# A change to a kernel

A Trainium2 kernel in Tile. Each change is traced through the code before it is run; then its result is given, and at the end why.

## The inputs

From the reference program:

~~~python
D_MODEL = 1024
BATCH = 1
SEQ = 512
DEPTH = 1
DEC_BATCH = 1
DEC_SEQ = 256
PAST_LEN = 128
RWKV_HEADS = 8
RWKV_HEAD_DIM = 64
RWKV_WIDTH = RWKV_HEADS * RWKV_HEAD_DIM
DECAY_LORA = 64
ICLR_LORA = 64
GATE_LORA = 128
RET_HEADS = 4
RET_HEAD_DIM = 128
RET_WIDTH = RET_HEADS * RET_HEAD_DIM
RET_CHUNK = 128
ROPE_BASE = 10000.0
D_FF = 2816
RWKV_COLS = 3 * RWKV_WIDTH + DECAY_LORA + ICLR_LORA + GATE_LORA
RET_COLS = 4 * RET_WIDTH
IN_COLS = RWKV_COLS + RET_COLS + 2 * D_MODEL
ALPHA = (2.0 * DEPTH) ** 0.25
BETA = (8.0 * DEPTH) ** -0.25
LN_EPS = 1e-5
RWKV_GN_EPS = 64e-5
RET_GN_EPS = 1e-6
F32 = jnp.float32
kernel_name = 'hybrid_rwkv7_retention_macaron_encoder'
_first_inputs = setup_inputs
_narrow_inputs = setup_inputs
~~~

The reference program's inputs, by name, type and shape:

~~~text
x_prompt: float32 [1, 512, 1024]
x_sample: float32 [1, 256, 1024]
ffn1_up: float32 [1, 1024, 5632]
ffn1_down: float32 [1, 2816, 1024]
ln1_g: float32 [1, 1024]
ln1_b: float32 [1, 1024]
w_in: float32 [1, 1024, 5888]
shift_prev: float32 [1, 1792]
shift_next: float32 [1, 1792]
rwkv_w0: float32 [1, 2, 512]
rwkv_w2: float32 [1, 2, 64, 512]
rwkv_a0: float32 [1, 2, 512]
rwkv_a2: float32 [1, 2, 64, 512]
rwkv_g2: float32 [1, 128, 512]
rwkv_k_k: float32 [1, 512]
rwkv_k_a: float32 [1, 512]
rwkv_r_k: float32 [1, 8, 64]
rwkv_lnx_g: float32 [1, 512]
rwkv_lnx_b: float32 [1, 512]
w_branch_a: float32 [1, 512, 1024]
w_branch_b: float32 [1, 512, 1024]
w_out: float32 [1, 1024, 1024]
ln2_g: float32 [1, 1024]
ln2_b: float32 [1, 1024]
ffn2_up: float32 [1, 1024, 5632]
ffn2_down: float32 [1, 2816, 1024]
ln3_g: float32 [1, 1024]
ln3_b: float32 [1, 1024]
~~~

## The kernel

This version passes the check below.

~~~python
from contextlib import ExitStack
import numpy as np
import concourse.bass as bass
import concourse.tile as tile
from concourse import mybir
F32 = mybir.dt.float32
F32R = mybir.dt.float32r
BF16 = mybir.dt.bfloat16
AF = mybir.ActivationFunctionType
ALU = mybir.AluOpType
AX = mybir.AxisListType
PSUM = bass.MemoryType.PSUM
DRAM = bass.MemoryType.DRAM
P = 128
D = 1024
KT = D // P
TP, TS = 512, 256
T = TP + TS
SEGS = ((0, TP), (TP, T))
FF = 2816
NF = FF // P
W = 512
NFT = W // P
NH = 64
C = 64
NC = T // C
RH = 4
ALPHA = 2.0 ** 0.25
LN_EPS = 1e-5
KAPPA = float(np.exp(-0.5))
RET_OFF = 384
RET_W = RET_OFF + TP
V_LN = {1: 0, 2: 16, 3: 32}
V_SP, V_SN, V_W0, V_A0 = 48, 62, 76, 84
V_KK, V_KA, V_RK, V_LG, V_LB = 92, 96, 100, 104, 108
NV = 112
class Builder:
    def __init__(self, ctx, tc, I, O, dbg=None):
        self.tc, self.nc, self.I, self.O, self.dbg = tc, tc.nc, I, O, dbg or {}
        self.const = ctx.enter_context(tc.tile_pool(name="const", bufs=1))
        self.wp = ctx.enter_context(tc.tile_pool(name="wp", bufs=2))
        self.xp = ctx.enter_context(tc.tile_pool(name="xp", bufs=8))
        self.dram = ctx.enter_context(tc.tile_pool(name="dr", bufs=1, space=DRAM))
        self.bp = None
        self.n = 0
    def nm(self, s):
        self.n += 1
        return f"{s}{self.n}"
    def psum(self, ctx, **bufs):
        self.pb = bufs
        self.ps = ctx.enter_context(self.tc.tile_pool(name=self.nm("ps"), bufs=1, space=PSUM))
    def pool(self, ctx, name, bufs):
        return ctx.enter_context(self.tc.tile_pool(name=self.nm(name), bufs=bufs))
    def b3(self, s, pool=None):
        return (pool or self.bp).tile([P, T], F32, tag="b3", name=self.nm(s))
    def mmps(self):
        return self.ps.tile([P, T], F32, tag="mm", name=self.nm("mm"), bufs=self.pb["mm"])
    def bank(self, tag="pc"):
        return self.ps.tile([P, 512], F32, tag=tag, name=self.nm(tag), bufs=self.pb[tag])
    def small(self, w, x):
        out = []
        for a, b in SEGS:
            ps = self.bank()[:, :b - a]
            self.nc.tensor.matmul(ps, w, x[:, a:b], start=True, stop=True)
            out.append((a, b, ps))
        return out
    def dump(self, key, ap, dst=None):
        if key in self.dbg:
            self.nc.sync.dma_start(self.dbg[key] if dst is None else dst(self.dbg[key]), ap)
    def load(self, name, shape, pool=None):
        t = (pool or self.const).tile(shape, F32, name=self.nm(name))
        self.nc.sync.dma_start(t, self.I[name])
        return t
    def consts(self):
        nc = self.nc
        self.vec = vec = self.load("vec", [P, NV])
        self.eps = self.const.tile([P, 4], F32, name="eps")
        for i, v in enumerate((4 * LN_EPS, LN_EPS, 64e-5, 1e-6)):
            nc.vector.memset(self.eps[:, i:i + 1], v)
        self.ones = self.const.tile([P, P], F32, name="ones")
        nc.vector.memset(self.ones, 1.0 / D)
        self.onesd = self.const.tile([P, P], F32, name="onesd")
        nc.vector.memset(self.onesd, 1.0 / P)
        self.ident = self.load("ident", [P, P])
        self.bones = self.load("bones", [P, P])
        self.bmean = self.const.tile([P, P], F32, name="bmean")
        nc.scalar.mul(self.bmean, self.bones, 1.0 / NH)
        self.mask = self.load("mask", [P, 1, 2, C])
        self.flip = self.load("flip", [C, C])
        self.vm = self.const.tile([P, 14], F32, name="vm")
        nc.vector.tensor_tensor(out=self.vm, in0=vec[:, V_SP:V_SP + 14], in1=vec[:, V_SN:V_SN + 14], op=ALU.add)
        nc.vector.tensor_scalar(self.vm, self.vm, -1.0, 1.0, ALU.mult, ALU.add)
        self.ka1 = self.const.tile([P, 4], F32, name="ka1")
        nc.vector.tensor_scalar(self.ka1, vec[:, V_KA:V_KA + 4], -1.0, 1.0, ALU.mult, ALU.add)
        self.ka2 = self.const.tile([P, 4], F32, name="ka2")
        nc.vector.tensor_scalar(self.ka2, self.ka1, 2.0, None, ALU.mult)
    def vcol(self, i):
        return self.vec[:, i:i + 1]
    def wtile(self, src, dims):
        nc = self.nc
        n = dims[0] * dims[1]
        raw = self.wp.tile([P, D], F32, tag="wr", name=self.nm("wr"))[:, :n]
        hi = self.wp.tile([P, D], F32R, tag="wh", name=self.nm("wh"))[:, :n]
        lo = self.wp.tile([P, D], F32R, tag="wl", name=self.nm("wl"))[:, :n]
        nc.sync.dma_start(raw.rearrange("p (a b) -> p a b", b=dims[1]), src)
        nc.scalar.copy(hi, raw)
        nc.vector.tensor_tensor(out=lo, in0=raw, in1=hi.bitcast(F32), op=ALU.subtract)
        return tuple(t.rearrange("p (a b) -> p a b", b=dims[1]) for t in (hi, lo))
    def split(self, src, hi, lo):
        self.nc.scalar.copy(hi, src)
        self.nc.vector.tensor_tensor(out=lo, in0=src, in1=hi.bitcast(F32), op=ALU.subtract)
    def mm3(self, ps, wt, xs, segs=SEGS):
        wh, wl = wt
        n = len(xs)
        for k, (xh, xl) in enumerate(xs):
            for i, (w, x) in enumerate(((wh, xh), (wh, xl), (wl, xh))):
                for a, b in segs:
                    o = ps[a, b] if isinstance(ps, dict) else ps[:, a:b]
                    self.nc.tensor.matmul(o, w[:, k], x[:, a:b], start=(k == 0 and i == 0),
                                          stop=(k == n - 1 and i == 2))
    def mmf(self, ps, w, x, segs=SEGS):
        for a, b in segs:
            self.nc.tensor.matmul(ps[:, a:b], w, x[:, a:b], start=True, stop=True)
    def proj(self, i):
        ps = self.mmps()
        self.mm3(ps, self.wtile(self.I["w_in"][i], (KT, P)), self.xs)
        return ps
    def xpair(self):
        h = self.xp.tile([P, T], F32R, tag="xh", name=self.nm("xh"))
        l = self.xp.tile([P, T], F32R, tag="xl", name=self.nm("xl"))
        return h, l
    def rsqrt(self, p, eps, o, t):
        nc = self.nc
        nc.scalar.activation(o, p, AF.Ln, bias=eps)
        nc.scalar.activation(o, o, AF.Exp, scale=-0.5)
        nc.vector.tensor_tensor(out=t, in0=o, in1=o, op=ALU.mult)
        nc.vector.scalar_tensor_tensor(out=t, in0=p, scalar=eps, in1=t, op0=ALU.add, op1=ALU.mult)
        nc.vector.scalar_tensor_tensor(out=o, in0=t, scalar=3.0, in1=o, op0=ALU.subtract, op1=ALU.mult)
    def layer_norm(self, pool, z, idx, eps_i, xs, seg, out=None):
        nc = self.nc
        g0 = V_LN[idx]
        a, b = seg
        n = b - a
        t2 = lambda s: pool.tile([P, TP], F32, tag="ln" + s, name=self.nm("ln"))[:, :n]
        acc, rs, tmp = t2("a"), t2("r"), t2("t")
        nc.vector.tensor_tensor(out=acc, in0=z[0][:, a:b], in1=z[1][:, a:b], op=ALU.add)
        for k in range(2, KT):
            nc.vector.tensor_tensor(out=acc, in0=acc, in1=z[k][:, a:b], op=ALU.add)
        mean = self.bank()[:, :n]
        nc.tensor.matmul(mean, self.ones, acc, start=True, stop=True)
        acc2 = t2("a")
        for k in range(KT):
            nc.vector.tensor_tensor(out=z[k][:, a:b], in0=z[k][:, a:b], in1=mean, op=ALU.subtract)
            dst = t2("s") if k else acc2
            nc.scalar.activation(dst, z[k][:, a:b], AF.Square)
            if k:
                nc.vector.tensor_tensor(out=acc2, in0=acc2, in1=dst, op=ALU.add)
        var = self.bank()[:, :n]
        nc.tensor.matmul(var, self.ones, acc2, start=True, stop=True)
        self.rsqrt(var, self.eps[:, eps_i:eps_i + 1], rs, tmp)
        for k in range(KT):
            zk = z[k][:, a:b]
            nc.vector.scalar_tensor_tensor(out=zk, in0=zk, scalar=-0.5, in1=rs, op0=ALU.mult, op1=ALU.mult)
            nc.scalar.activation(zk, zk, AF.Identity, bias=self.vcol(g0 + 8 + k), scale=self.vcol(g0 + k))
            if xs is not None:
                self.split(zk, xs[k][0][:, a:b], xs[k][1][:, a:b])
            if out is not None:
                nc.sync.dma_start(out[:, k, a:b], zk)
    def ffn(self, z, xs, up, down, after):
        nc = self.nc
        chunks, j = [], 0
        for n in (8, 7, 7):
            chunks.append(list(range(j, j + n)))
            j += n
        with ExitStack() as ctx:
            hp = self.pool(ctx, "hp", 9)
            hs = {}
            def do_up(j):
                pg = self.mmps()
                self.mm3(pg, self.wtile(up[j, :, 0], (KT, P)), xs)
                s = self.b3("s")
                nc.scalar.activation(s, pg, AF.Silu)
                pu = self.mmps()
                self.mm3(pu, self.wtile(up[j, :, 1], (KT, P)), xs)
                nc.vector.tensor_tensor(out=s, in0=s, in1=pu, op=ALU.mult)
                h = hp.tile([P, T], F32R, tag="hh", name=self.nm("hh"))
                l = hp.tile([P, T], F32R, tag="hl", name=self.nm("hl"))
                self.split(s, h, l)
                hs[j] = (h, l)
            def do_down(ci, segs=SEGS):
                ch = chunks[ci]
                a, b = segs[0][0], segs[-1][1]
                for n in range(KT):
                    ps = self.mmps()
                    self.mm3(ps, self.wtile(down[n, :, ch[0]:ch[-1] + 1], (len(ch), P)), [hs[j] for j in ch], segs)
                    if ci == 0:
                        nc.vector.scalar_tensor_tensor(out=z[n], in0=z[n], scalar=2.0 * ALPHA, in1=ps,
                                                       op0=ALU.mult, op1=ALU.add)
                    else:
                        nc.vector.tensor_tensor(out=z[n][:, a:b], in0=z[n][:, a:b], in1=ps[:, a:b], op=ALU.add)
            for ci, ch in enumerate(chunks):
                for q, j in enumerate(ch):
                    do_up(j)
                    if q == 0 and ci:
                        do_down(ci - 1)
            for seg in SEGS:
                do_down(len(chunks) - 1, (seg,))
                after(seg)
    def rope(self, ps, hi, lo):
        nc = self.nc
        sw, t = self.b3("sw", self.rb), self.b3("rt", self.rb)
        nc.scalar.copy(sw[0:NH], ps[NH:P])
        nc.scalar.copy(sw[NH:P], ps[0:NH])
        for a, b in SEGS:
            nc.vector.tensor_tensor(out=t[:, a:b], in0=ps[:, a:b], in1=self.cos[:, :b - a], op=ALU.mult)
            nc.vector.tensor_tensor(out=sw[:, a:b], in0=sw[:, a:b], in1=self.sin[:, :b - a], op=ALU.mult)
        nc.vector.tensor_tensor(out=t, in0=t, in1=sw, op=ALU.add)
        self.split(t, hi, lo)
    def ret_pools(self, ctx):
        rp = self.rp = self.pool(ctx, "rp", 1)
        self.rb = self.pool(ctx, "rb", 3)
        self.cos = self.load("cos", [P, TP], rp)
        self.sin = self.load("sin", [P, TP], rp)
    def ret_values(self, hp):
        nc, I, rp = self.nc, self.I, self.rp
        vh = rp.tile([P, 6, 256], F32R, tag="vh", name=self.nm("vh"))
        vl = rp.tile([P, 6, 256], F32R, tag="vl", name=self.nm("vl"))
        pv = []
        ws = []
        for kh in range(2):
            i = 22 + 2 * hp
            src = I["w_in"][i:i + 2, :, 4 * kh:4 * kh + 4].rearrange("w p k c -> p w k c")
            raw = self.wp.tile([P, 2, 4, P], F32, tag="wr", name=self.nm("wr"))
            wh = self.wp.tile([P, 2, 4, P], F32R, tag="wh", name=self.nm("wh"))
            wl = self.wp.tile([P, 2, 4, P], F32R, tag="wl", name=self.nm("wl"))
            for w in range(2):
                nc.sync.dma_start(raw[:, w], src[:, w])
            self.split(raw, wh, wl)
            ws.append((wh, wl))
        for tt in range(6):
            if tt % 3 == 0:
                pv.append(self.mmps())
            dst = pv[tt // 3][:, (tt % 3) * 256:(tt % 3) * 256 + 256]
            ts = slice(tt * P, tt * P + P)
            for k in range(KT):
                xh, xl = self.xs[k]
                wh, wl = ws[k // 4]
                for q, (x, w) in enumerate(((xh, wh), (xh, wl), (xl, wh))):
                    nc.tensor.matmul(dst, x[:, ts], w[:, :, k % 4], start=(k == 0 and q == 0),
                                     stop=(k == KT - 1 and q == 2))
            if tt % 3 < 2:
                continue
            g = tt // 3
            v = self.b3("v", self.rb)
            nc.scalar.copy(v, pv[g])
            mu = rp.tile([P, 6, 1], F32, tag="mu", name=self.nm("mu"))
            v3 = v.rearrange("p (a e) -> p a e", e=P)
            nc.vector.tensor_reduce(out=mu, in_=v3, op=ALU.add, axis=AX.X)
            nc.vector.tensor_scalar(mu, mu, 1.0 / P, None, ALU.mult)
            nc.vector.tensor_tensor(out=v3, in0=v3, in1=mu.to_broadcast([P, 6, P]), op=ALU.subtract)
            sl = slice(3 * g, 3 * g + 3)
            self.split(v.rearrange("p (a e) -> p a e", e=256), vh[:, sl], vl[:, sl])
        self.rv = (vh, vl)
        yield
    def ret_seq(self, yd):
        nc, I, rp = self.nc, self.I, self.rp
        for h in range(RH):
            if h % 2 == 0:
                yield from self.ret_values(h // 2)
            hc = slice(h % 2 * P, h % 2 * P + P)
            vh, vl = (t[:, :, hc] for t in self.rv)
            qk = []
            for part in range(2):
                hi = rp.tile([P, T], F32R, tag=f"qh{part}", name=self.nm("qh"))
                lo = rp.tile([P, T], F32R, tag=f"ql{part}", name=self.nm("ql"))
                self.rope(self.proj(14 + 4 * part + h), hi, lo)
                qk.append((hi, lo))
                yield
            (qh, ql), (kh, kl) = qk
            G = rp.tile([P, RET_W], F32, tag="G", name=self.nm("G"))
            nc.sync.dma_start(G, I["ret"][h])
            sh = rp.tile([P, 5 * TP], F32R, tag="sh", name=self.nm("sh"))
            sl = rp.tile([P, 5 * TP], F32R, tag="sl", name=self.nm("sl"))
            at = lambda a, j, n: slice(4 * a + j * n, 4 * a + j * n + n)
            segs = lambda j: [(a, b) for a, b in SEGS if a + j * P < b]
            for j in range(TP // P):
                sp_ = self.mmps()
                for a, b in segs(j):
                    js = slice(a + j * P, a + j * P + P)
                    for q, (k, x) in enumerate(((kh, qh), (kh, ql), (kl, qh))):
                        nc.tensor.matmul(sp_[:, a:b], k[:, js], x[:, a:b], start=(q == 0), stop=(q == 2))
                s = self.b3("s", self.rb)
                g0 = RET_OFF - j * P
                for a, b in segs(j):
                    nc.vector.tensor_tensor(out=s[:, a:b], in0=sp_[:, a:b], in1=G[:, g0:g0 + b - a], op=ALU.mult)
                for a, b in segs(j):
                    sj = at(a, j, b - a)
                    self.split(s[:, a:b], sh[:, sj], sl[:, sj])
                yield
            gs = self.b3("gs", self.rb)
            nc.scalar.activation(gs, self.proj(26 + h), AF.Silu)
            op = self.mmps()
            for a, b in SEGS:
                nj = (b - a) // P
                for j in range(nj):
                    for q, (v, x) in enumerate(((vh, sh), (vh, sl), (vl, sh))):
                        nc.tensor.matmul(op[:, a:b], v[:, a // P + j], x[:, at(a, j, b - a)], start=(j == 0 and q == 0),
                                         stop=(j == nj - 1 and q == 2))
            rs, sq = self.b3("ors", self.rb), self.b3("osq", self.rb)
            nc.scalar.activation(sq, op, AF.Square)
            nc.vector.tensor_tensor(out=gs, in0=op, in1=gs, op=ALU.mult)
            for a, b, var in self.small(self.onesd, sq):
                self.rsqrt(var, self.eps[:, 3:4], rs[:, a:b], sq[:, a:b])
            nc.vector.scalar_tensor_tensor(out=rs, in0=gs, scalar=-0.5, in1=rs, op0=ALU.mult, op1=ALU.mult)
            nc.sync.dma_start(yd[h], rs)
            self.dump("yb", rs, lambda d: d[:, h])
            yield
    def shift(self, i, o):
        nc = self.nc
        ps = self.proj(i)
        nc.scalar.activation(o, ps, AF.Copy, scale=self.vm[:, i:i + 1])
        for a, b in SEGS:
            nc.vector.scalar_tensor_tensor(out=o[:, a + 1:b], in0=ps[:, a:b - 1], scalar=self.vcol(V_SP + i),
                                           in1=o[:, a + 1:b], op0=ALU.mult, op1=ALU.add)
            nc.vector.scalar_tensor_tensor(out=o[:, a:b - 1], in0=ps[:, a + 1:b], scalar=self.vcol(V_SN + i),
                                           in1=o[:, a:b - 1], op0=ALU.mult, op1=ALU.add)
        return o
    def prep(self, fill):
        nc = self.nc
        dt = lambda n, w: self.dram.tile([n, P, w], F32, name=self.nm("dd"))
        self.ard, self.kbd, self.vrd, self.ydd = dt(8, 2 * T), dt(8, 2 * T), dt(8, T), dt(8, T)
        self.bvd, self.ggd = dt(4, T), dt(4, T)
        self.pcs = self.const.tile([P, 2 * NFT, NC, 1], F32, name="pcs")
        pp = self.pp
        if True:
            lo = self.load("lora", [P, 2, W], pp)
            g2 = self.load("g2", [P, W], pp)
            self.reset = pp.tile([P, NC, C], BF16, name="reset")
            nc.vector.memset(self.reset, 1.0)
            nc.vector.memset(self.reset[:, :, 0:1], 0.0)
            lt = pp.tile([P, T], F32, name="lt")
            u = self.shift(12, self.t3("t"))
            nc.scalar.activation(lt[0:64], u[0:64], AF.Tanh)
            nc.scalar.copy(lt[64:P], u[64:P])
            sg = self.shift(13, self.t3("r"))
            nc.scalar.activation(sg, sg, AF.Sigmoid)
            for f in range(NFT):
                g = self.t3("e1")
                for a, b, ps in self.small(g2[:, f * P:f * P + P], sg):
                    nc.scalar.copy(g[:, a:b], ps)
                nc.sync.dma_start(self.ggd[f], g)
            for f in range(NFT):
                self.prep_f(f, lt, lo[:, :, f * P:f * P + P], fill)
            while fill():
                pass
    def t3(self, tag):
        bufs = {"k": 2, "r": 2, "e1": 2, "a": 3, "vc": 2}.get(tag, 1)
        return self.pp.tile([P, T], F32, tag=tag, name=self.nm(tag), bufs=bufs)
    def prep_f(self, f, lt, lo, fill):
        nc, pp = self.nc, self.pp
        ch = lambda t: t.rearrange("p (c t) -> p c t", t=C)
        k = self.shift(4 + f, self.t3("k"))
        fill()
        kk, t, m = self.t3("kk"), self.t3("t"), self.t3("m")
        nc.scalar.activation(kk, k, AF.Copy, scale=self.vcol(V_KK + f))
        nc.scalar.activation(t, kk, AF.Square)
        for a, b, ss in self.small(self.bones, t):
            nc.vector.tensor_scalar(m[:, a:b], ss, 1e-24, 65536.0, ALU.max, ALU.mult)
        nc.scalar.activation(t, m, AF.Ln)
        nc.scalar.activation(t, t, AF.Exp, scale=-0.5)
        nc.vector.tensor_tensor(out=m, in0=m, in1=t, op=ALU.mult)
        nc.vector.tensor_tensor(out=m, in0=m, in1=t, op=ALU.mult)
        nc.vector.scalar_tensor_tensor(out=t, in0=m, scalar=3.0, in1=t, op0=ALU.subtract, op1=ALU.mult)
        nc.vector.scalar_tensor_tensor(out=kk, in0=kk, scalar=-128.0, in1=t, op0=ALU.mult, op1=ALU.mult)
        r = self.shift(f, self.t3("r"))
        fill()
        aa = []
        for d in range(2):
            u = 2 * f + d
            rev = (lambda t: t[:, ::-1]) if d else (lambda t: t)
            e2, e1 = self.t3("e2"), self.t3("e1")
            for p, q, zw in self.small(lo[0:64, d], lt[0:64]):
                nc.scalar.activation(e1[:, p:q], zw, AF.Sigmoid, bias=self.vcol(V_W0 + 4 * d + f))
            a = self.t3("a")
            for p, q, za in self.small(lo[64:P, d], lt[64:P]):
                nc.scalar.activation(a[:, p:q], za, AF.Sigmoid, bias=self.vcol(V_A0 + 4 * d + f))
            nc.vector.tensor_tensor_scan(e2, self.reset.rearrange("p c t -> p (c t)"), rev(e1), 0.0, ALU.mult, ALU.add)
            nc.scalar.activation(e1, e2, AF.Exp, scale=-KAPPA)
            nc.scalar.activation(e2, e2, AF.Exp, scale=KAPPA)
            aa.append(a)
            fill()
            ar = pp.tile([P, NC, 2, C], F32, tag="ar", name=self.nm("ar"))
            kb = pp.tile([P, NC, 2, C], F32, tag="kb", name=self.nm("kb"))
            e1c, e2c, kkc = ch(e1), ch(e2), ch(rev(kk))
            nc.scalar.copy(self.pcs[:, u], e1c[:, :, C - 1:C])
            nc.scalar.copy(ar[:, :, 1, 0:1], kkc[:, :, 0:1])
            nc.vector.tensor_tensor(out=ar[:, :, 1, 1:C], in0=kkc[:, :, 1:C], in1=e1c[:, :, 0:C - 1], op=ALU.mult)
            nc.vector.tensor_tensor(out=ar[:, :, 0], in0=ch(rev(r)), in1=e1c, op=ALU.mult)
            kt, bt, ac = kb[:, :, 0], kb[:, :, 1], ch(rev(a))
            nc.scalar.activation(kt, ac, AF.Identity, bias=self.ka1[:, f:f + 1], scale=self.vcol(V_KA + f))
            nc.vector.tensor_tensor(out=kt, in0=kt, in1=ch(rev(k)), op=ALU.mult)
            nc.vector.tensor_tensor(out=kt, in0=kt, in1=e2c, op=ALU.mult)
            nc.vector.tensor_tensor(out=bt, in0=ac, in1=kkc, op=ALU.mult)
            nc.vector.scalar_tensor_tensor(out=bt, in0=bt, scalar=-1.0, in1=e2c, op0=ALU.mult, op1=ALU.mult)
            nc.sync.dma_start(self.ard[u], ar.rearrange("p c a t -> p (c a t)"))
            nc.sync.dma_start(self.kbd[u], kb.rearrange("p c a t -> p (c a t)"))
            fill()
        v = self.shift(8 + f, self.t3("v"))
        fill()
        vc = self.t3("vc")
        for a, b, vmean in self.small(self.bmean, v):
            nc.vector.tensor_tensor(out=vc[:, a:b], in0=v[:, a:b], in1=vmean, op=ALU.subtract)
        nc.sync.dma_start(self.vrd[2 * f], vc)
        fill()
        vr = self.t3("vc")
        nc.scalar.copy(vr, vc[:, ::-1])
        nc.sync.dma_start(self.vrd[2 * f + 1], vr)
        q = aa[0]
        nc.vector.tensor_tensor(out=q, in0=q, in1=aa[1], op=ALU.add)
        nc.scalar.activation(q, q, AF.Identity, bias=self.ka2[:, f:f + 1], scale=self.vcol(V_KA + f))
        nc.vector.tensor_tensor(out=q, in0=q, in1=k, op=ALU.mult)
        nc.vector.scalar_tensor_tensor(out=q, in0=q, scalar=self.vcol(V_RK + f), in1=r, op0=ALU.mult, op1=ALU.mult)
        for a, b, bon in self.small(self.bones, q):
            nc.vector.tensor_tensor(out=v[:, a:b], in0=v[:, a:b], in1=bon, op=ALU.mult)
        nc.sync.dma_start(self.bvd[f], v)
    def gate(self, i, gd):
        t = self.sp.tile([P, T], F32, tag="gt", name=self.nm("gt"))
        wt = self.wtile(self.I["w_in"][30 + i], (KT, P))
        ps = {(a, b): self.bank("m1")[:, :b - a] for a, b in SEGS}
        self.mm3(ps, wt, self.xs)
        for (a, b), p in ps.items():
            self.nc.scalar.activation(t[:, a:b], p, AF.Sigmoid)
        self.nc.sync.dma_start(gd[i], t)
    def scan(self, gd):
        nc = self.nc
        with ExitStack() as ctx:
            self.sp = sp = self.pool(ctx, "sp", 2)
            self.sbd = {}
            for d in range(2):
                for q in range(2):
                    t = sp.tile([P, P], F32, name=self.nm("sbd"), bufs=1)
                    nc.gpsimd.memset(t, 0.0)
                    self.sbd[d, q] = t
            for f in range(NFT):
                self.pair(f)
            for i in range(2 * KT):
                self.gate(i, gd)
    def pair(self, f):
        sp = self.sp
        us = [self.load_unit(2 * f)]
        self.scores(*us[0])
        self.outer(*us[0])
        us.append(self.load_unit(2 * f + 1))
        self.scores(*us[1])
        x = self.invert_load([t[3] for t in us])
        self.outer(*us[1])
        self.invert(x)
        for d in range(2):
            self.join(d, us[d][3])
        for i in range(8):
            for d in range(2):
                ar, _, _, sc, vu = us[d]
                for q in range(2):
                    c0, n = ((4, 8), (0, 4))[q] if d else ((0, 8), (8, 4))[q]
                    if i < n:
                        self.step(d, q, i, c0 + i, i == n - 1, ar, sc, vu, self.pcs[:, 2 * f + d])
        for d in range(2):
            ar = us[d][0]
            yt = sp.tile([P, T], F32, tag="yt", name=self.nm("yt"), bufs=1)
            for a, b in SEGS:
                py = self.bank(f"st{d}")[:, :b - a]
                for c in range(a // C, b // C):
                    cd = NC - 1 - c if d else c
                    self.nc.tensor.transpose(py[:, c * C - a:c * C + C - a],
                                             ar[0:64, cd].rearrange("p a t -> p (a t)"),
                                             self.flip if d else self.ident[0:64, 0:64])
                self.nc.scalar.copy(yt[:, a:b], py)
            self.nc.sync.dma_start(self.ydd[2 * f + d], yt)
    def load_unit(self, u):
        nc, sp = self.nc, self.sp
        ar = sp.tile([P, NC, 2, C], F32, tag="ar", name=self.nm("ar"), bufs=3)
        kb = sp.tile([P, NC, 2, C], F32, tag="kb", name=self.nm("kb"), bufs=1)
        vr = sp.tile([P, T], F32, tag="vr", name=self.nm("vr"), bufs=1)
        nc.sync.dma_start(kb.rearrange("p c a t -> p (c a t)"), self.kbd[u])
        nc.sync.dma_start(ar.rearrange("p c a t -> p (c a t)"), self.ard[u])
        nc.sync.dma_start(vr, self.vrd[u])
        sc = sp.tile([P, NC, 2, 3, C], F32, tag="sc", name=self.nm("sc"), bufs=3)
        vu = sp.tile([P, NC, 2, C], F32, tag="vu", name=self.nm("vu"), bufs=3)
        return ar, kb, vr, sc, vu
    def scores(self, ar, kb, vr, sc, vu):
        nc = self.nc
        flat = lambda t: t.rearrange("p a t -> p (a t)")
        for g in range(3):
            cs = slice(4 * g, 4 * g + 4)
            pb = [self.bank().rearrange("p (c a s) -> p c a s", a=2, s=C) for _ in range(2)]
            for i in range(4):
                c = 4 * g + i
                for h in range(2):
                    hs = slice(64 * h, 64 * h + 64)
                    nc.tensor.matmul(flat(pb[h][:, i]), flat(kb[hs, c]), flat(ar[hs, c]), start=True, stop=True)
            for h in range(2):
                nc.vector.tensor_tensor(out=sc[:, cs, h, 0:3:2], in0=pb[h], in1=self.mask.to_broadcast([P, 4, 2, C]),
                                        op=ALU.mult)
    def outer(self, ar, kb, vr, sc, vu):
        nc = self.nc
        flat = lambda t: t.rearrange("p a t -> p (a t)")
        for g in range(3):
            cs = slice(4 * g, 4 * g + 4)
            pt = self.bank().rearrange("p (c h s) -> p c h s", h=2, s=C)
            for i in range(4):
                nc.tensor.transpose(flat(pt[:, i]), flat(kb[:, 4 * g + i]), self.ident)
            nc.scalar.copy(sc[:, cs, :, 1], pt)
            pt = self.bank().rearrange("p (c s) -> p c s", s=P)
            for i in range(2):
                c0 = (4 * g + 2 * i) * C
                nc.tensor.transpose(pt[:, i], vr[:, c0:c0 + P], self.ident)
            for e in range(2):
                nc.scalar.copy(vu[0:64, 4 * g + e:4 * g + 4:2].rearrange("p c h t -> p c (h t)"),
                               pt[64 * e:64 * e + 64, 0:2])
            pw = self.bank().rearrange("p (c h s) -> p c h s", h=2, s=C)
            for i in range(4):
                c = 4 * g + i
                for h in range(2):
                    nc.tensor.matmul(pw[64:P, i, h], sc[0:64, c, h, 2], vu[0:64, c, h], start=True, stop=True)
            nc.scalar.copy(vu[64:P, cs], pw[64:P])
    def invert_load(self, scs):
        nc, sp = self.nc, self.sp
        d1 = self.dram.tile([2, 2, 24, 32, 32], F32, name=self.nm("d1"))
        x = sp.tile([96, 32, 32], F32, tag="x", name=self.nm("x"), bufs=1)
        blk = [[sc[64 + 32 * i:96 + 32 * i, :, :, 2, 32 * i:32 * i + 32].rearrange("p c h t -> p (c h) t")
                for i in range(2)] for sc in scs]
        for u in range(2):
            for i in range(2):
                nc.sync.dma_start(d1[u, i].rearrange("b r c -> r b c"), blk[u][i])
        nc.sync.dma_start(x, d1.rearrange("u i b r c -> (u i b) r c"))
        return x, blk
    def invert(self, xb):
        nc, sp = self.nc, self.sp
        x, blk = xb
        d2 = self.dram.tile([2, 2, 24, 32, 32], F32, name=self.nm("d2"))
        tm = sp.tile([96, 240], F32, tag="xt", name=self.nm("xt"), bufs=1)
        for t in range(30, 0, -1):
            n = 31 - t
            tv = tm[:, :t * n].rearrange("p (a b) -> p a b", b=n)
            nc.vector.tensor_tensor(out=tv, in0=x[:, 0:t, t:t + 1].to_broadcast([96, t, n]),
                                    in1=x[:, t:t + 1, t + 1:].to_broadcast([96, t, n]), op=ALU.mult)
            nc.vector.tensor_tensor(out=x[:, 0:t, t + 1:], in0=x[:, 0:t, t + 1:], in1=tv, op=ALU.add)
        nc.vector.memset(x.rearrange("p a b -> p (a b)")[:, ::33], 1.0)
        nc.sync.dma_start(d2.rearrange("u i b r c -> (u i b) r c"), x)
        for u in range(2):
            for i in range(2):
                nc.sync.dma_start(blk[u][i], d2[u, i].rearrange("b r c -> r b c"))
    def join(self, d, sc):
        nc, sp = self.nc, self.sp
        xt = sp.tile([P, 24, 32], F32, tag="xtr", name=self.nm("xtr"), bufs=1)
        sc2 = sc.rearrange("p c h a t -> p (c h) a t")[:, :, 2]
        nc.vector.transpose(out=xt[64:96], in_=sc2[64:96, :, 0:32])
        for lo, hi in ((0, 16), (16, 24)):
            pq = self.bank(f"st{d}").rearrange("p (b s) -> p b s", s=32)
            for b in range(lo, hi):
                nc.tensor.matmul(pq[96:P, b - lo], sc2[64:96, b, 32:64], xt[64:96, b], start=True, stop=True)
            nc.vector.tensor_copy(xt[96:P, lo:hi], pq[96:P, :hi - lo])
            pq = self.bank(f"st{d}").rearrange("p (b s) -> p b s", s=32)
            for b in range(lo, hi):
                nc.tensor.matmul(pq[64:96, b - lo], xt[96:P, b], sc2[96:P, b, 32:64], start=True, stop=True)
            nc.vector.tensor_copy(sc2[64:96, lo:hi, 32:64], pq[64:96, :hi - lo])
    def step(self, d, s, i, c, last, ar, sc, vu, pc):
        nc, sp = self.nc, self.sp
        flat = lambda t: t.rearrange("p a t -> p (a t)")
        y = flat(ar[0:64, c])
        S = self.sbd[d, s]
        st = self.bank(f"st{d}")
        pw, pu, ps = st[:, 0:128], st[64:P, 128:256], st[:, 256:384]
        w = vu[64:P, c]
        if i:
            nc.tensor.matmul(pw, flat(ar[:, c]), S, start=True, stop=True)
            wt = sp.tile([P, 2, C], F32, tag=f"wt{d}{s}", name=self.nm("wt"), bufs=1)
            nc.vector.tensor_tensor(out=flat(wt[64:P]), in0=pw[64:P], in1=flat(w), op=ALU.add)
            nc.scalar.copy(y, pw[0:64])
            w = wt[64:P]
            sd = sp.tile([P, P], F32, tag=f"sd{d}{s}", name=self.nm("sd"), bufs=1)
            nc.scalar.activation(sd, S, AF.Copy, scale=pc[:, c])
        for h in range(2):
            nc.tensor.matmul(pu[:, 64 * h:64 * h + 64], sc[64:P, c, h, 2], w[:, h], start=True, stop=True)
        nc.vector.tensor_copy(flat(vu[64:P, c]), pu)
        for h in range(2):
            nc.tensor.matmul(ps[:, 64 * h:64 * h + 64], flat(sc[:, c, h, 0:2]), vu[:, c, h], start=True, stop=True)
        if not last:
            for h in range(2):
                hs = slice(64 * h, 64 * h + 64)
                if i:
                    nc.vector.scalar_tensor_tensor(out=S[hs, hs], in0=ps[64:P, hs], scalar=pc[hs, c],
                                                   in1=sd[hs, hs], op0=ALU.mult, op1=ALU.add)
                else:
                    nc.vector.tensor_scalar(S[hs, hs], ps[64:P, hs], pc[hs, c], None, ALU.mult)
        if i:
            nc.vector.tensor_tensor(out=y, in0=ps[0:64], in1=y, op=ALU.add)
        else:
            nc.scalar.copy(y, ps[0:64])
    def branch(self, raws, pool):
        out = []
        for raw in raws:
            h = pool.tile([P, T], F32R, tag="yh", name=self.nm("yh"))
            l = pool.tile([P, T], F32R, tag="yl", name=self.nm("yl"))
            self.split(raw, h, l)
            out.append((h, l))
        return out
    def load_b3(self, src):
        t = self.b3("ld")
        self.nc.sync.dma_start(t, src)
        return t
    def finish(self, f):
        nc = self.nc
        y, y1 = self.load_b3(self.ydd[2 * f]), self.load_b3(self.ydd[2 * f + 1])
        bv, g = self.load_b3(self.bvd[f]), self.load_b3(self.ggd[f])
        nc.vector.tensor_tensor(out=y, in0=y, in1=y1, op=ALU.add)
        sq, rs = y1, self.b3("yrs")
        nc.scalar.activation(sq, y, AF.Square)
        for a, b, var in self.small(self.bmean, sq):
            self.rsqrt(var, self.eps[:, 2:3], rs[:, a:b], sq[:, a:b])
        nc.vector.scalar_tensor_tensor(out=y, in0=y, scalar=-0.5, in1=rs, op0=ALU.mult, op1=ALU.mult)
        nc.scalar.activation(y, y, AF.Identity, bias=self.vcol(V_LB + f), scale=self.vcol(V_LG + f))
        nc.vector.tensor_tensor(out=y, in0=y, in1=bv, op=ALU.add)
        nc.vector.tensor_tensor(out=y, in0=y, in1=g, op=ALU.mult)
        self.dump("ya", y, lambda dd: dd[:, f])
        return y
    def merge(self, zp, yb, gd):
        nc, I = self.nc, self.I
        with ExitStack() as ctx0:
            mp = self.pool(ctx0, "mp", 8)
            ms = []
            with ExitStack() as ctx:
                self.bp = self.pool(ctx, "b3", 11)
                yp = self.pool(ctx, "yp", 4)
                m = [self.b3("m", zp) for _ in range(KT)]
                for part, (w, g0) in enumerate((("w_b", KT), ("w_a", 0))):
                    if part:
                        ys = self.branch((self.finish(f) for f in range(NFT)), yp)
                    else:
                        ys = self.branch((self.load_b3(yb[h]) for h in range(RH)), yp)
                    for n in range(KT):
                        s = self.load_b3(gd[g0 + n])
                        ps = self.mmps()
                        self.mm3(ps, self.wtile(I[w][n], (4, P)), ys)
                        if part:
                            nc.vector.tensor_tensor(out=s, in0=s, in1=ps, op=ALU.mult)
                            nc.vector.tensor_tensor(out=m[n], in0=m[n], in1=s, op=ALU.add)
                            h = mp.tile([P, T], F32R, tag="mh", name=self.nm("mh"))
                            l = mp.tile([P, T], F32R, tag="ml", name=self.nm("ml"))
                            self.split(m[n], h, l)
                            ms.append((h, l))
                            self.dump("mix", m[n], lambda d: d[:, n])
                        else:
                            nc.vector.tensor_tensor(out=m[n], in0=s, in1=ps, op=ALU.mult)
            lp = self.pool(ctx0, "lp", 2)
            z = [self.b3("z", zp) for _ in range(KT)]
            for n in range(KT):
                h, l = self.xs[n]
                nc.scalar.mul(z[n], h.bitcast(F32), ALPHA)
                nc.vector.scalar_tensor_tensor(out=z[n], in0=l.bitcast(F32), scalar=ALPHA, in1=z[n], op0=ALU.mult, op1=ALU.add)
            self.xs = [self.xpair() for _ in range(KT)]
            for seg in SEGS:
                a, b = seg
                for n in range(KT):
                    ps = self.mmps()
                    self.mm3(ps, self.wtile(I["w_out"][n], (KT, P)), ms, (seg,))
                    nc.vector.tensor_tensor(out=z[n][:, a:b], in0=z[n][:, a:b], in1=ps[:, a:b], op=ALU.add)
                self.layer_norm(lp, z, 2, 1, self.xs, seg)
        return z
    def build(self, stages=9):
        nc, I, O = self.nc, self.I, self.O
        yb = self.dram.tile([4, P, T], F32, name="ybd")
        gd = self.dram.tile([2 * KT, P, T], F32, name="gd")
        with ExitStack() as ctx:
            self.psum(ctx, mm=3, pc=2)
            self.first(ctx)
        with ExitStack() as ctx:
            self.psum(ctx, mm=3, pc=2)
            self.pp = self.pool(ctx, "pp", 1)
            self.ret_pools(ctx)
            seq = self.ret_seq(yb)
            self.prep(lambda: next(seq, 0) is None)
        with ExitStack() as ctx:
            self.psum(ctx, m1=2, pc=2, st0=2, st1=2)
            self.scan(gd)
        with ExitStack() as ctx:
            self.psum(ctx, mm=3, pc=2)
            zp = self.pool(ctx, "zp", 8)
            z = self.merge(zp, yb, gd)
            for k in range(KT):
                self.dump("x2", z[k], lambda d: d[:, k])
            self.bp = self.pool(ctx, "b3", 3)
            lp = self.pool(ctx, "lp", 2)
            self.ffn(z, self.xs, I["f2u"], I["f2d"], lambda seg: self.layer_norm(lp, z, 3, 0, None, seg, O["y"]))
    def first(self, ctx):
        nc, I = self.nc, self.I
        zp = self.pool(ctx, "zp", 8)
        self.bp = self.pool(ctx, "b3", 3)
        lp = self.pool(ctx, "lp", 2)
        z = [self.b3("z", zp) for _ in range(KT)]
        xs = [self.xpair() for _ in range(KT)]
        for a, b in SEGS:
            for k in range(KT):
                nc.sync.dma_start(z[k][:, a:b], I["xT"][:, k, a:b])
                self.split(z[k][:, a:b], xs[k][0][:, a:b], xs[k][1][:, a:b])
        self.consts()
        def after(seg):
            if seg[0] == 0:
                self.xs = [self.xpair() for _ in range(KT)]
            self.layer_norm(lp, z, 1, 0, self.xs, seg)
        self.ffn(z, xs, I["f1u"], I["f1d"], after)
        for k in range(KT):
            self.dump("x1", z[k], lambda d: d[:, k])
def tokens_t(a, b):
    x = np.concatenate([a.reshape(TP, D), b.reshape(TS, D)], 0)
    return np.ascontiguousarray(x.T.reshape(KT, P, T).transpose(1, 0, 2))
def host_arrays(inputs):
    g = {k: np.asarray(v) for k, v in inputs.items()}
    A = {}
    A["xT"] = tokens_t(g["x_prompt"], g["x_sample"])
    for n, (u, d) in (("1", ("ffn1_up", "ffn1_down")), ("2", ("ffn2_up", "ffn2_down"))):
        A[f"f{n}u"] = g[u][0].reshape(KT, P, 2, NF, P).transpose(3, 1, 2, 0, 4)
        A[f"f{n}d"] = g[d][0].reshape(NF, P, KT, P).transpose(2, 1, 0, 3)
    w_in = g["w_in"][0]
    cols = np.arange(w_in.shape[1])
    q0 = 3 * W + 256
    for part in range(2):
        for h in range(RH):
            s = q0 + part * W + h * P
            cols[s:s + P] = s + np.concatenate([np.arange(0, P, 2), np.arange(1, P, 2)])
    A["w_in"] = w_in[:, cols].reshape(KT, P, 46, P).transpose(2, 1, 0, 3)
    A["w_a"] = g["w_branch_a"][0].reshape(4, P, KT, P).transpose(2, 1, 0, 3)
    A["w_b"] = g["w_branch_b"][0].reshape(4, P, KT, P).transpose(2, 1, 0, 3)
    A["w_out"] = g["w_out"][0].reshape(KT, P, KT, P).transpose(2, 1, 0, 3)
    rows = [g[k][0].reshape(-1, P) for k in (
        "ln1_g", "ln1_b", "ln2_g", "ln2_b", "ln3_g", "ln3_b", "shift_prev", "shift_next", "rwkv_w0", "rwkv_a0",
        "rwkv_k_k", "rwkv_k_a", "rwkv_r_k", "rwkv_lnx_g", "rwkv_lnx_b")]
    A["vec"] = np.concatenate(rows, 0).T
    A["lora"] = np.concatenate([g["rwkv_w2"][0].transpose(1, 0, 2), g["rwkv_a2"][0].transpose(1, 0, 2)], 0)
    A["g2"] = g["rwkv_g2"][0]
    f32 = np.float32
    A["ident"] = np.eye(P, dtype=f32)
    A["bones"] = np.kron(np.eye(2), np.ones((NH, NH))).astype(f32)
    s = np.arange(C)
    strict = (s[:, None] < s[None, :]).astype(f32)
    incl = (s[:, None] <= s[None, :]).astype(f32)
    A["mask"] = np.tile(np.concatenate([incl, strict], 1), (2, 1)).reshape(P, 1, 2, C)
    A["flip"] = np.ascontiguousarray(np.eye(C, dtype=f32)[::-1])
    angle = np.float32(1.0) / np.power(np.float32(10000.0), np.linspace(0.0, 1.0, NH, dtype=f32))
    theta = (np.arange(TP, dtype=f32)[None, :] * np.concatenate([angle, angle])[:, None]).astype(f32)
    A["cos"] = np.cos(theta).astype(f32)
    A["sin"] = (np.sin(theta) * np.where(np.arange(P) < NH, -1.0, 1.0)[:, None]).astype(f32)
    m = np.arange(RET_W)[None, :] - RET_OFF - np.arange(P)[:, None]
    gam = 1.0 - 2.0 ** (-5.0 - np.arange(RH))
    A["ret"] = np.stack([(gm ** np.abs(m)) * (P ** -0.5) for gm in gam]).astype(f32)
    return {k: np.ascontiguousarray(v) for k, v in A.items()}
_OUTS = {"y": (P, KT, T)}
def kernel(**inputs):
    import concourse.bacc as _bacc
    import concourse.tile as _tile
    from concourse.bass_utils import run_bass_kernel_spmd as _run
    arrays = host_arrays(inputs)
    nc = _bacc.Bacc("TRN2", target_bir_lowering=False, num_devices=1)
    I = {k: nc.dram_tensor(f"in_{k}", v.shape, mybir.dt.from_np(v.dtype), kind="ExternalInput").ap()
         for k, v in arrays.items()}
    O = {k: nc.dram_tensor(f"out_{k}", s, F32, kind="ExternalOutput").ap() for k, s in _OUTS.items()}
    with _tile.TileContext(nc) as tc, ExitStack() as ctx:
        Builder(ctx, tc, I, O).build()
    r = _run(nc, [{f"in_{k}": v for k, v in arrays.items()}], core_ids=[0])
    y = r.results[0]["out_y"].transpose(1, 0, 2).reshape(D, T).T
    return (np.ascontiguousarray(y[:TP]).reshape(1, TP, D), np.ascontiguousarray(y[TP:]).reshape(1, TS, D))
~~~

## The check

Each version is built for the chip and then run in the instruction-level simulator with its race detector on. The run must end, and the outputs must be finite and agree with the reference within bounds. A version can fail by a data race, a semaphore race, a deadlock, NaN or inf, wrong values, a read of memory that it has not written, or a refusal by the build. The simulator fills memory that was never written with NaN and refuses most reads of bytes that still belong to an earlier tile. Tile gives a tile its slot at its first write; tiles of one tag take their slots in the order in which the code first writes them, while other ready work may be reordered; a deadlock over slots is found when the kernel is built.

## Change 1, to the kernel above

~~~diff
--- before.py
+++ after.py
@@ -39,7 +39,6 @@
         self.tc, self.nc, self.I, self.O, self.dbg = tc, tc.nc, I, O, dbg or {}
         self.const = ctx.enter_context(tc.tile_pool(name="const", bufs=1))
         self.wp = ctx.enter_context(tc.tile_pool(name="wp", bufs=2))
-        self.xp = ctx.enter_context(tc.tile_pool(name="xp", bufs=8))
         self.dram = ctx.enter_context(tc.tile_pool(name="dr", bufs=1, space=DRAM))
         self.bp = None
         self.n = 0
@@ -296,7 +295,7 @@
                 for a, b in segs(j):
                     sj = at(a, j, b - a)
                     self.split(s[:, a:b], sh[:, sj], sl[:, sj])
-                yield
+                yield True
             gs = self.b3("gs", self.rb)
             nc.scalar.activation(gs, self.proj(26 + h), AF.Silu)
             op = self.mmps()
@@ -354,7 +353,7 @@
             while fill():
                 pass
     def t3(self, tag):
-        bufs = {"k": 2, "r": 2, "e1": 2, "a": 3, "vc": 2}.get(tag, 1)
+        bufs = {"k": 2, "r": 2, "e1": 2, "a": 3}.get(tag, 1)
         return self.pp.tile([P, T], F32, tag=tag, name=self.nm(tag), bufs=bufs)
     def prep_f(self, f, lt, lo, fill):
         nc, pp = self.nc, self.pp
@@ -424,17 +423,20 @@
             nc.vector.tensor_tensor(out=v[:, a:b], in0=v[:, a:b], in1=bon, op=ALU.mult)
         nc.sync.dma_start(self.bvd[f], v)
     def gate(self, i, gd):
-        t = self.sp.tile([P, T], F32, tag="gt", name=self.nm("gt"))
-        wt = self.wtile(self.I["w_in"][30 + i], (KT, P))
-        ps = {(a, b): self.bank("m1")[:, :b - a] for a, b in SEGS}
-        self.mm3(ps, wt, self.xs)
-        for (a, b), p in ps.items():
-            self.nc.scalar.activation(t[:, a:b], p, AF.Sigmoid)
+        t = self.b3("gt", self.gp)
+        self.nc.scalar.activation(t, self.proj(30 + i), AF.Sigmoid)
         self.nc.sync.dma_start(gd[i], t)
-    def scan(self, gd):
+    def fillers(self, yb, gd):
+        gates = iter(range(2 * KT))
+        for score in self.ret_seq(yb):
+            yield
+            if score:
+                self.gate(next(gates), gd)
+                yield
+    def scan(self, yb, gd, mbd):
         nc = self.nc
         with ExitStack() as ctx:
-            self.sp = sp = self.pool(ctx, "sp", 2)
+            self.sp = sp = self.pool(ctx, "sp", 4)
             self.sbd = {}
             for d in range(2):
                 for q in range(2):
@@ -443,8 +445,15 @@
                     self.sbd[d, q] = t
             for f in range(NFT):
                 self.pair(f)
-            for i in range(2 * KT):
-                self.gate(i, gd)
+            self.bp = self.pool(ctx, "b3", 2)
+            ys = self.branch((self.load_b3(yb[h]) for h in range(RH)), self.pool(ctx, "yp", 4))
+            for n in range(KT):
+                s = self.load_b3(gd[KT + n])
+                ps = {(a, b): self.bank("m1")[:, :b - a] for a, b in SEGS}
+                self.mm3(ps, self.wtile(self.I["w_b"][n], (4, P)), ys)
+                for (a, b), p in ps.items():
+                    nc.vector.tensor_tensor(out=s[:, a:b], in0=s[:, a:b], in1=p, op=ALU.mult)
+                nc.sync.dma_start(mbd[n], s)
     def pair(self, f):
         sp = self.sp
         us = [self.load_unit(2 * f)]
@@ -478,14 +487,14 @@
             self.nc.sync.dma_start(self.ydd[2 * f + d], yt)
     def load_unit(self, u):
         nc, sp = self.nc, self.sp
-        ar = sp.tile([P, NC, 2, C], F32, tag="ar", name=self.nm("ar"), bufs=3)
+        ar = sp.tile([P, NC, 2, C], F32, tag="ar", name=self.nm("ar"))
         kb = sp.tile([P, NC, 2, C], F32, tag="kb", name=self.nm("kb"), bufs=1)
         vr = sp.tile([P, T], F32, tag="vr", name=self.nm("vr"), bufs=1)
         nc.sync.dma_start(kb.rearrange("p c a t -> p (c a t)"), self.kbd[u])
         nc.sync.dma_start(ar.rearrange("p c a t -> p (c a t)"), self.ard[u])
         nc.sync.dma_start(vr, self.vrd[u])
-        sc = sp.tile([P, NC, 2, 3, C], F32, tag="sc", name=self.nm("sc"), bufs=3)
-        vu = sp.tile([P, NC, 2, C], F32, tag="vu", name=self.nm("vu"), bufs=3)
+        sc = sp.tile([P, NC, 2, 3, C], F32, tag="sc", name=self.nm("sc"))
+        vu = sp.tile([P, NC, 2, C], F32, tag="vu", name=self.nm("vu"))
         return ar, kb, vr, sc, vu
     def scores(self, ar, kb, vr, sc, vu):
         nc = self.nc
@@ -624,69 +633,66 @@
         nc.vector.tensor_tensor(out=y, in0=y, in1=g, op=ALU.mult)
         self.dump("ya", y, lambda dd: dd[:, f])
         return y
-    def merge(self, zp, yb, gd):
+    def merge(self, zp, gd, mbd):
         nc, I = self.nc, self.I
         with ExitStack() as ctx0:
             mp = self.pool(ctx0, "mp", 8)
             ms = []
             with ExitStack() as ctx:
-                self.bp = self.pool(ctx, "b3", 11)
+                self.bp = self.pool(ctx, "b3", 8)
                 yp = self.pool(ctx, "yp", 4)
-                m = [self.b3("m", zp) for _ in range(KT)]
-                for part, (w, g0) in enumerate((("w_b", KT), ("w_a", 0))):
-                    if part:
-                        ys = self.branch((self.finish(f) for f in range(NFT)), yp)
-                    else:
-                        ys = self.branch((self.load_b3(yb[h]) for h in range(RH)), yp)
-                    for n in range(KT):
-                        s = self.load_b3(gd[g0 + n])
-                        ps = self.mmps()
-                        self.mm3(ps, self.wtile(I[w][n], (4, P)), ys)
-                        if part:
-                            nc.vector.tensor_tensor(out=s, in0=s, in1=ps, op=ALU.mult)
-                            nc.vector.tensor_tensor(out=m[n], in0=m[n], in1=s, op=ALU.add)
-                            h = mp.tile([P, T], F32R, tag="mh", name=self.nm("mh"))
-                            l = mp.tile([P, T], F32R, tag="ml", name=self.nm("ml"))
-                            self.split(m[n], h, l)
-                            ms.append((h, l))
-                            self.dump("mix", m[n], lambda d: d[:, n])
-                        else:
-                            nc.vector.tensor_tensor(out=m[n], in0=s, in1=ps, op=ALU.mult)
+                ys = self.branch((self.finish(f) for f in range(NFT)), yp)
+                for n in range(KT):
+                    s, m = self.load_b3(gd[n]), self.load_b3(mbd[n])
+                    ps = self.mmps()
+                    self.mm3(ps, self.wtile(I["w_a"][n], (4, P)), ys)
+                    nc.vector.tensor_tensor(out=s, in0=s, in1=ps, op=ALU.mult)
+                    nc.vector.tensor_tensor(out=m, in0=m, in1=s, op=ALU.add)
+                    h = mp.tile([P, T], F32R, tag="mh", name=self.nm("mh"))
+                    l = mp.tile([P, T], F32R, tag="ml", name=self.nm("ml"))
+                    self.split(m, h, l)
+                    ms.append((h, l))
+                    self.dump("mix", m, lambda d: d[:, n])
             lp = self.pool(ctx0, "lp", 2)
             z = [self.b3("z", zp) for _ in range(KT)]
             for n in range(KT):
-                h, l = self.xs[n]
-                nc.scalar.mul(z[n], h.bitcast(F32), ALPHA)
-                nc.vector.scalar_tensor_tensor(out=z[n], in0=l.bitcast(F32), scalar=ALPHA, in1=z[n], op0=ALU.mult, op1=ALU.add)
+                nc.sync.dma_start(z[n], self.x1d[:, n])
             self.xs = [self.xpair() for _ in range(KT)]
             for seg in SEGS:
                 a, b = seg
                 for n in range(KT):
                     ps = self.mmps()
                     self.mm3(ps, self.wtile(I["w_out"][n], (KT, P)), ms, (seg,))
-                    nc.vector.tensor_tensor(out=z[n][:, a:b], in0=z[n][:, a:b], in1=ps[:, a:b], op=ALU.add)
+                    nc.vector.scalar_tensor_tensor(out=z[n][:, a:b], in0=z[n][:, a:b], scalar=ALPHA, in1=ps[:, a:b],
+                                                   op0=ALU.mult, op1=ALU.add)
                 self.layer_norm(lp, z, 2, 1, self.xs, seg)
         return z
     def build(self, stages=9):
         nc, I, O = self.nc, self.I, self.O
         yb = self.dram.tile([4, P, T], F32, name="ybd")
         gd = self.dram.tile([2 * KT, P, T], F32, name="gd")
+        mbd = self.dram.tile([KT, P, T], F32, name="mbd")
+        self.x1d = self.dram.tile([P, KT, T], F32, name="x1d")
+        with ExitStack() as cx:
+            self.xp = self.pool(cx, "xp", 8)
+            with ExitStack() as ctx:
+                self.psum(ctx, mm=3, pc=2)
+                self.first(ctx)
+            with ExitStack() as ctx:
+                self.psum(ctx, mm=3, pc=2)
+                self.pp = self.pool(ctx, "pp", 1)
+                self.gp = self.pool(ctx, "gp", 1)
+                self.ret_pools(ctx)
+                seq = self.fillers(yb, gd)
+                self.prep(lambda: next(seq, 0) is None)
+        with ExitStack() as ctx:
+            self.psum(ctx, m1=2, pc=2, st0=2, st1=2)
+            self.scan(yb, gd, mbd)
         with ExitStack() as ctx:
             self.psum(ctx, mm=3, pc=2)
-            self.first(ctx)
-        with ExitStack() as ctx:
-            self.psum(ctx, mm=3, pc=2)
-            self.pp = self.pool(ctx, "pp", 1)
-            self.ret_pools(ctx)
-            seq = self.ret_seq(yb)
-            self.prep(lambda: next(seq, 0) is None)
-        with ExitStack() as ctx:
-            self.psum(ctx, m1=2, pc=2, st0=2, st1=2)
-            self.scan(gd)
-        with ExitStack() as ctx:
-            self.psum(ctx, mm=3, pc=2)
+            self.xp = self.pool(ctx, "xp", 8)
             zp = self.pool(ctx, "zp", 8)
-            z = self.merge(zp, yb, gd)
+            z = self.merge(zp, gd, mbd)
             for k in range(KT):
                 self.dump("x2", z[k], lambda d: d[:, k])
             self.bp = self.pool(ctx, "b3", 3)
@@ -707,7 +713,7 @@
         def after(seg):
             if seg[0] == 0:
                 self.xs = [self.xpair() for _ in range(KT)]
-            self.layer_norm(lp, z, 1, 0, self.xs, seg)
+            self.layer_norm(lp, z, 1, 0, self.xs, seg, self.x1d)
         self.ffn(z, xs, I["f1u"], I["f1d"], after)
         for k in range(KT):
             self.dump("x1", z[k], lambda d: d[:, k])
~~~

### Trace

1. Hunks in order.
- `xp` leaves `__init__`; it is opened in `build` as `self.pool(cx, "xp", 8)` and again in the last block.
- `ret_seq`: the yield after each score block becomes `yield True`.
- `t3`: the entry `"vc": 2` is dropped, so tag `vc` takes the default of 1 slot.
- `gate`: uses `proj` (PSUM tag `mm`) and a `b3` tile from the new pool `gp`, instead of `m1` banks and `sp` tag `gt`.
- `fillers`: a generator wrapping `ret_seq` and issuing gates.
- `scan`: pool `sp` has 4 default slots; after the pairs, `w_b` products are written to `mbd`.
- `load_unit`: `ar`, `sc`, `vu` go from 3 slots to 4.
- `merge`: only the `w_a` half remains, with `b3` at 8 slots; `m` comes from `mbd` and `z` from `x1d`, and ALPHA is folded into the first add.
- `build`: new DRAM tiles `mbd` and `x1d`, and new scopes.
- `after`: `layer_norm` also writes `self.x1d`.

2. Generator protocol. `fill` is `next(seq, 0) is None`. Could `yield True` end the drain loop early? `fillers` receives the True as `score` and itself yields only bare `yield`, so `fill` sees None until exhaustion, then 0. Gate count: 4 heads times `TP // P` = 4 score blocks is 16 True values, and `range(2 * KT)` holds 16. The first True issues gate 0, the eighth gate 7, the sixteenth gate 15. `next(gates)` never runs dry, and `while fill()` finishes the sequence before `prep` returns.

3. Gate in the prep phase. `self.proj(30 + i)` reaches block 45 of 46. The product [P, 768] in an `mm` tile is read by one ScalarE activation into SBUF, as `gs` does from `proj(26 + h)`. Tag `mm` has 3 slots. Does any producer hold `mm` tiles over a yield? `sp_` is consumed by the multiply before `yield True`, `pv` is copied into `v` before its yield, and `shift` reads its `ps` before returning. The one-slot `gp` tile is written, sent to `gd[i]` and released; gate 1 waits only for gate 0's DMA. No cycle there.

4. Tag `vc`, now one slot. The lines of `prep_f`, which no hunk touches, are:
`vc = self.t3("vc")`, with two subtractions `out=vc[:, a:b]`;
`nc.sync.dma_start(self.vrd[2 * f], vc)`; `fill()`;
`vr = self.t3("vc")`; `nc.scalar.copy(vr, vc[:, ::-1])`; `nc.sync.dma_start(self.vrd[2 * f + 1], vr)`.
Trip f=0: the first subtraction gives `vc` the only slot of the tag. Its accessors are the subtractions, the DMA to `vrd[0]`, and the ScalarE copy, which reads `vc[:, ::-1]`. The slot is released only after all of them. `vr` is another tile of the same tag, and its first write is that same copy. So the copy needs the slot before it can be scheduled, while the slot is freed only once the copy has read `vc`.

5. Could something break this cycle? `t3` passes `bufs=bufs` with `.get(tag, 1)`, and `"vc"` is absent from `{"k": 2, "r": 2, "e1": 2, "a": 3}`, so the value is 1. The pool `pp` also has `bufs=1`. No write to `vr` precedes the copy, and no other tile takes over the read of `vc`. Reordering other ready work does not help: the instruction waits on its own completion. The old count of 2 served exactly this overlap. The cycle appears at f=0 and would repeat for f=1 to 3.

6. Space in prep, since a refusal could compete with the slot cycle. `pp`: 15 tiles of 3072 = 46080, `ar` and `kb` 12288, `lora` 4096, `g2` 2048, `reset` 1536, `lt` 3072, sum 69120. `gp` 3072. Retention pools: cos and sin 4096, `rb` 9216, `vh`/`vl` 12288, `mu` 32, q/k 12288, `G` 3584, `sh`/`sl` 20480, sum 61984. `wp` 24576, `xp` 49152, const 4320. Total 212224, against about 208 KiB. It fits, and the 3072 taken from `vc` equals the 3072 given to `gp`.

7. Space in scan. `ar` 24576, `kb` 6144, `vr` 3072, `sc` 4 × 18432 = 73728, `vu` 24576, `sbd` 2048, `x` 4096, `xt` 960, `xtr` 3072, `yt` 3072, `wt` 2048, `sd` 2048: 149440. With `b3` 6144, `yp` 24576, `wp` 24576 and const 4320 the total is 209056, below about 208 KiB. Closing `xp` beforehand makes the room. PSUM there keeps 2+2+2+2 = 8 banks.

8. The `w_b` part of scan. `load_b3` through 2 slots: each loaded tile is split before the next is needed, because `branch` consumes a generator. Then `s` is loaded from `gd[KT + n]`, written by gates 8 to 15 in prep, multiplied by `m1` banks of 512 and 256 columns and stored to `mbd[n]`. Each VectorE multiply has one PSUM input, within the one-PSUM-tensor limit in the Trainium skill's PSUM page.

9. Merge. `finish` has five `b3` tiles live (`y`, `y1`, `bv`, `g`, `rs`), and 8 slots cover them; `y` is split before the next `finish`. `m` reads `mbd[n]`, written for n = 0..7. `z[n]` reads `x1d[:, n]`, whose columns 0:512 and 512:768 come from the two `layer_norm` calls via `out[:, k, a:b]`. Then z·ALPHA + ps is applied once per segment, so the arithmetic matches the old residual. Old `self.xs` has no reader after prep.

10. Weighing. Generator, gates, DRAM hand-offs and both tight space sums close. The one fault is tag `vc`: `nc.scalar.copy(vr, vc[:, ::-1])` must obtain the slot that it alone can free. It holds on every schedule and would be met while Tile assigns slots, before any simulation. The forecast is a deadlock found at build.

Verdict before the run: it deadlocks (chance of passing: 2 in 100).

### Result

The version deadlocked.

~~~text
DeadlockException: Deadlock detected!
Tile vc575_5203 (needed by I-5204, InstTensorCopy from kernel.py::415) is waiting for a slot of tag 'vc' of pool 'pp449' (bufs=1); all of that tag's slots are held by vc570_5187.
Tile pc668_5926 (needed by I-5927, InstMatmult from kernel.py::63) is waiting for a slot of tag 'pc' of pool 'ps448' (bufs=2); all of that tag's slots are held by pc660_5854, pc661_5856.
Tile G876_7627 (needed by I-7628, InstDMACopy from kernel.py::280) is waiting for a slot of tag 'G' of pool 'rp451' (bufs=1); all of that tag's slots are held by G797_6988.
Tile v724_6338 (needed by I-6394, InstActivation from kernel.py::320) is waiting for a slot of tag 'v' of pool 'pp449' (bufs=1); all of that tag's slots are held by v649_5774.
Tile mm760_6696 (needed by I-6703, InstMatmult from kernel.py::118) is waiting for a slot of tag 'mm' of pool 'ps448' (bufs=3); all of that tag's slots are held by mm725_6339, mm750_6519, mm753_6600.
Tile wr806_7021 (needed by I-7024, InstDMACopy from kernel.py::104) is waiting for a slot of tag 'wr' of pool 'wp' (bufs=2); all of that tag's slots are held by wr779_6843, wr785_6905.
Tile wh780_6844 (needed by I-6847, InstTensorCopy from kernel.py::105) is waiting for a slot of tag 'wh' of pool 'wp' (bufs=2); all of that tag's slots are held by wh762_6698, wh768_6760.
If the tiles on a line above must be live at the same time, raise bufs= for their tag or give some of them another tag.
  line 773, in kernel: with _tile.TileContext(nc) as tc, ExitStack() as ctx:
~~~

## Trying a fix

Step 4 found this: `vc575_5203` is `vr`, first written by the copy I-5204 at line 415, and `vc570_5187`, which that copy reads, holds the one slot. Tag `m` is idle there and costs no space; restoring two `vc` slots would exceed step 6's limit of about 208 KiB.

~~~diff
--- before.py
+++ after.py
@@ -412,5 +412,5 @@
         nc.sync.dma_start(self.vrd[2 * f], vc)
         fill()
-        vr = self.t3("vc")
+        vr = self.t3("m")
         nc.scalar.copy(vr, vc[:, ::-1])
         nc.sync.dma_start(self.vrd[2 * f + 1], vr)
~~~

`vr` now waits only for the last reader of this trip's `m`, the `scalar_tensor_tensor` that finishes `t` long before, so the copy no longer waits on itself. The next trip's `m` waits for the DMA to `vrd[2 * f + 1]`, which depends on nothing later. Shape and slot count stay, so prep keeps 212224 bytes. The remaining risk is a fault in the gates, `mbd` or `x1d` paths that the deadlock hid; their recount shows none. Chance of passing: 91 in 100.

The patched version passed the check.

The run confirms that the build ends and that the outputs stay within bounds; the patched version was not run on a chip. The patch cures the fault for the check. It adds an order: the next trip's first write of `m` waits for the store to `vrd[2 * f + 1]`. Tag `e2` is also idle at the copy and could take `vr`, but no run tested that.

## Why change 1 failed

The rule is that a tile takes its slot at its first write and gives it back only after all its accessors. An instruction that reads one tile of a one-slot tag and first writes another tile of it therefore waits for itself. The rule comes from the stated behaviour of Tile, and the message confirms it. Before the change the second `vc` slot protected the reversed copy.

On a chip. The build stops while the instructions are being ordered, so no program exists and nothing reaches a chip.

The trace in hindsight. Steps 4 and 5 decided it, and they hold. The recount gives 15 `t3` tiles (46080 bytes), 212224 bytes in the prep phase and 209056 in the scan, the latter two both below about 208 KiB. The 16 True yields match `range(2 * KT)`.

The pass of the patched version agrees with what steps 2, 3 and 6 to 9 closed by reading: the generator's end, the gates in prep, both space sums and the hand-offs through `mbd` and `x1d`. It ran them together and tested none alone. Step 5's repeat for f=1 to 3 was not shown, since the build of the failing version stopped at its first deadlock.

To carry over. When a change lowers a tag's slot count, look for an instruction that reads one tile of the tag while making the first write of another tile of it. With one slot that instruction waits for itself. The same deadlock follows with any slot count when no slot of the tag can come free until after the new tile's first write, whether the uses that hold the slots are in that instruction or depend on it through others.
